# A change to a kernel

A Trainium2 kernel in raw Bass for eight cores. Each change is traced through the code before it is run; then its result is given, and at the end why.

## The inputs

From the reference program:

~~~python
D_MODEL = 2048
BATCH = 2
SEQ = 8192
DEPTH = 1
CHUNK = 128
A_HEADS = 8
A_WIDTH = D_MODEL
A_HEAD_DIM = A_WIDTH // A_HEADS
B_WIDTH = D_MODEL
CONV_WIDTH = 3
N_BRANCH = 2
DN_ALPHA = (2.0 * DEPTH) ** 0.25
DN_BETA = (8.0 * DEPTH) ** -0.25
LN_EPS = 1e-5
IN_WIDTHS = (A_WIDTH, A_WIDTH, A_WIDTH, B_WIDTH, B_WIDTH, B_WIDTH, B_WIDTH, D_MODEL, D_MODEL)
IN_COLS = 3 * A_WIDTH + 4 * B_WIDTH + N_BRANCH * D_MODEL
def setup_inputs(seed: int = 0) -> dict:
    key = jax.random.key(seed)
    ks = jax.random.split(key, 16)
    nrm = jax.random.normal
    x = nrm(ks[0], (BATCH, SEQ, D_MODEL), jnp.float32)
    w_in = nrm(ks[1], (DEPTH, D_MODEL, IN_COLS), jnp.float32) * D_MODEL ** -0.5
    b_gate = 0.02 * nrm(ks[2], (DEPTH, N_BRANCH * D_MODEL), jnp.float32)
    ln_v_g = 1.0 + 0.02 * nrm(ks[3], (DEPTH, A_WIDTH), jnp.float32)
    ln_v_b = 0.02 * nrm(ks[4], (DEPTH, A_WIDTH), jnp.float32)
    w_s = nrm(ks[5], (DEPTH, A_HEADS, CHUNK, CHUNK), jnp.float32) * (0.5 * CHUNK ** -0.5)
    b_s = 1.0 + 0.02 * nrm(ks[6], (DEPTH, A_HEADS, CHUNK), jnp.float32)
    conv_w = nrm(ks[7], (DEPTH, CONV_WIDTH, B_WIDTH), jnp.float32) * CONV_WIDTH ** -0.5
    conv_b = 0.02 * nrm(ks[8], (DEPTH, B_WIDTH), jnp.float32)
    w_oa = nrm(ks[9], (DEPTH, A_WIDTH, D_MODEL), jnp.float32) * (A_WIDTH ** -0.5 * DN_BETA)
    w_ob = nrm(ks[10], (DEPTH, B_WIDTH, D_MODEL), jnp.float32) * (B_WIDTH ** -0.5 * DN_BETA)
    w_out = nrm(ks[11], (DEPTH, D_MODEL, D_MODEL), jnp.float32) * (D_MODEL ** -0.5 * DN_BETA)
    ln_g = 1.0 + 0.02 * nrm(ks[12], (DEPTH, D_MODEL), jnp.float32)
    ln_b = 0.02 * nrm(ks[13], (DEPTH, D_MODEL), jnp.float32)
    return {"x": x, "w_in": w_in, "b_gate": b_gate, "ln_v_g": ln_v_g, "ln_v_b": ln_v_b,
            "w_s": w_s, "b_s": b_s, "conv_w": conv_w, "conv_b": conv_b,
            "w_oa": w_oa, "w_ob": w_ob, "w_out": w_out, "ln_g": ln_g, "ln_b": ln_b}
~~~

## The kernel

This version passes the check below. Parts that the changes do not touch are left out, as marked.

~~~python
import numpy as np
import concourse.bass as bass
import concourse.mybir as mybir
from concourse.bass_utils import run_bass_kernel_spmd
F32 = mybir.dt.float32
BF16 = mybir.dt.bfloat16
U8 = mybir.dt.uint8
ALU = mybir.AluOpType
AF = mybir.ActivationFunctionType
N_CORES = 8
D = 2048
KC = D // 128
SEQ = 8192
TOK = 2048
HALO = 2
LN_EPS = 1e-5
DN_ALPHA = 2.0 ** 0.25
NV = 8
NSLAB = 8 + 64 + 32
NQ = 160
NCH = TOK // 128
TILES = ((1, 1), (1, 0), (0, 1), (0, 0))
def q_u(h, tp): return 4 * h + 2 * tp
def q_z(h, tp): return 4 * h + 2 * tp + 1
def q_b(j, m, tp): return 32 + 8 * j + 2 * m + tp
def q_g(s, tp): return 96 + 2 * s + tp if s < 13 else 122 + 3 * tp + s - 13
def q_o(tp, pr, b, r): return 128 + 16 * tp + 4 * pr + 2 * b + r
def w_uz(h, m): return NV + 2 * h + m
def w_b(j, m): return NV + 16 + 4 * j + m
def w_g(s): return NV + 48 + s
def w_o(q): return NV + 64 + q - 128
SLAB_OF = [0] * NQ
SIDE_OF = [0] * NQ
# ... lines 34 to 48 left out
FIRST_Q = {w: SLAB_OF.index(w) for w in range(NV, NSLAB)}
LAST_Q = {w: NQ - 1 - SLAB_OF[::-1].index(w) for w in range(NV, NSLAB)}
V_ITEMS = [[(0, 0), (0, 1), (1, 0), (1, 1), (0, 2), (0, 3), (1, 2), (1, 3)]] + [[divmod(i, 4) for i in range(8)]] * 15
def v_head(g, hh): return 2 * (g // 4) + hh
def v_done(h): return 8 * (4 * (h // 2) + 3) + (8 if h % 2 else 4)
def mx_tiles(h, tp): return [4 * (4 * (h // 2) + 2 * tp + t) + 2 * (h % 2) + dh for t in range(2) for dh in range(2)]
LOAD_AT = {w: LAST_Q[w - 3] + 1 if w - 3 >= NV else 0 for w in range(NV + 2, NSLAB)}
SUMS_AT = {w: LAST_Q[w - 2] + 1 if w - 2 >= NV else 0 for w in range(NV + 1, NSLAB)}
W_OWN = w_g(15)
SUMS_AT[W_OWN] = FIRST_Q[W_OWN] - 1
def sums_of(w): return 2 if w == W_OWN else w % 2
DG = [(c, n) for p in range(2) for c in range(4) for n in (2 * p, 2 * p + 1)]
DG += [(c, n) for c in range(4, NCH) for n in range(4)]
NXY = 6
def build_program():
    nc = bass.Bass("TRN2", target_bir_lowering=False)
    xT_d = nc.dram_tensor("xT", [16, 128, 2048], F32, kind="ExternalInput").ap()
    xh_d = nc.dram_tensor("xh", [128, 32], F32, kind="ExternalInput").ap()
    xtok_d = nc.dram_tensor("xtok", [TOK, D], F32, kind="ExternalInput").ap()
    w_v_d = nc.dram_tensor("w_v", [8, 128, 4096], F32, kind="ExternalInput").ap()
    w_q_d = nc.dram_tensor("w_q", [64, 128, 4096], F32, kind="ExternalInput").ap()
    w_o_d = nc.dram_tensor("w_o", [16, 128, 4096], F32, kind="ExternalInput").ap()
    w_out_d = nc.dram_tensor("w_out", [4, 128, 8192], F32, kind="ExternalInput").ap()
    wsT_d = nc.dram_tensor("wsT", [128, 8 * 128], F32, kind="ExternalInput").ap()
    bs_t = nc.dram_tensor("bs", [8, 128], F32, kind="ExternalInput")
    pp_d = nc.dram_tensor("pp", [128, 128], F32, kind="ExternalInput").ap()
    lng_t = nc.dram_tensor("lng", [1, D], F32, kind="ExternalInput")
    lnb_t = nc.dram_tensor("lnb", [1, D], F32, kind="ExternalInput")
    out_d = nc.dram_tensor("out", [TOK, D], F32, kind="ExternalOutput").ap()
    mx_d = nc.dram_tensor("mx_s", [16, 128, 4, 512], F32).ap()
    y_d = nc.dram_tensor("y_s", [4, 128, 6, 8, 512], BF16).ap()
    g_d = nc.dram_tensor("g_s", [32, 128, 4, 512], F32).ap()
    wo_s = nc.dram_tensor("wo_s", [16, 128, 4096], BF16).ap()
    wf_s = nc.dram_tensor("wf_s", [4, 128, 8192], BF16).ap()
    mg_d = nc.dram_tensor("mg_s", [4, 128, 16, 512], BF16).ap()
    XB = 57344
    RAW_O = 2 * XB
    R2_O = RAW_O + 3 * 8192
    T_O = R2_O + 32768
    PP_O = T_O + 36864
    ST_O = PP_O + 576
    XH_O = ST_O + 2048
    ARENA = XH_O + 64
    assert ARENA <= 212000, ARENA
    arena = nc.alloc_sbuf_tensor("arena", [128, ARENA], U8)
    ps = nc.alloc_psum_tensor("ps", [128, 8, 512], F32)
    def view(off, nbytes, dt, pattern=None, **kw):
        v = arena[:, off:off + nbytes].bitcast(dt)
        if pattern is not None:
            v = v.rearrange(pattern, **kw)
        return v
    XR = [[view(s * XB + b * 8192, 8192, BF16, "p (k t) -> p k t", k=8) for b in range(7)] for s in range(2)]
    XRX = [[view(s * XB + b * 8192, 8192, BF16, "p (h k t) -> p k h t", h=2, k=8) for b in range(7)] for s in range(2)]
    XRF = [[view(s * XB + b * 8192, 8192, BF16) for b in range(7)] for s in range(2)]
    XTRA = [[view(R2_O + s * 16384 + b * 8192, 8192, BF16) for b in range(2)] for s in range(2)]
    def xplain(tp, par, j):
        if par == j:
            return XRF[tp][par]
        return XTRA[tp][0] if par == 0 else XTRA[tp][1]
    RAW = [view(RAW_O + i * 8192, 8192, BF16) for i in range(3)]
    SUMS_O = (R2_O, R2_O + 10240, T_O + 26624)
    SUMS = [view(o, 10240, BF16, "p (s k c) -> p s k c", s=5, k=8) for o in SUMS_O]
    SUMF = [view(o, 10240, BF16, "p (s f) -> p s f", s=5) for o in SUMS_O]
    S2 = [view(R2_O + 20480 + i * 2048, 2048, F32) for i in range(2)]
    TE = view(R2_O + 24576, 2048, F32)
    GB = view(R2_O + 26624, 2048, F32)
    GV = [view(T_O + i * 1024, 1024, F32) for i in range(12)]
    VH = [view(T_O + 12288 + i * 512, 512, BF16) for i in range(16)]
    CC = view(T_O + 20480, 8192, F32, "p (k t) -> p k t", k=16)
    WSB = view(T_O + 28672, 2048, BF16, "p (h t) -> p h t", h=8)
    MX = [view(T_O + 30720 + i * 2048, 2048, F32) for i in range(3)]
    MXB = view(T_O, 8192, F32, "p (s t) -> p s t", s=4)
    UB = view(T_O + 12288, 8192, F32, "p (s t) -> p s t", s=4)
    YS = view(T_O + 20512, 8192, BF16, "p (s t) -> p s t", s=8)
    SZ = [view(T_O + 30720 + i * 2048, 2048, F32) for i in range(2)]
    HB = [view(T_O + i * 8200, 8200, F32) for i in range(2)]
    TMP = view(T_O + 16400, 4096, F32)
    HBH = view(T_O, 16400, F32, "p (c t) -> p c t", c=2)[:, :, 0:2]
    GT = [view(T_O + i * 8192, 8192, F32, "p (s t) -> p s t", s=4) for i in range(2)]
    OG = [[view(T_O + (1 - b) * 16384 + r * 8192, 8192, F32, "p (s t) -> p s t", s=4) for r in range(2)] for b in range(2)]
    MGT = [view(o, 4096, BF16, "p (c t f) -> p c t f", c=2, t=2) for o in (T_O + 32768, R2_O + 28672)]
    WO = [view((n // 2) * XB + (n % 2) * 16384, 16384, BF16, "p (k n) -> p k n", k=KC) for n in range(4)]
    WOF = [view((n // 2) * XB + (n % 2) * 16384, 16384, BF16) for n in range(4)]
    MGS = [view(s * XB + 32768, 16384, BF16, "p (k t) -> p k t", k=KC) for s in range(2)]
    XY = [view(RAW_O + i * 8192, 8192, F32) for i in (2, 0, 3, 1, 4, 5)]
    LNG = view(T_O, 8192, F32)
    LNB = view(T_O + 8192, 8192, F32)
    PP = view(PP_O, 512, F32)
    STAT = view(ST_O, 2048, F32)
    XHS = STAT[:, 160:164]
    XHALO = view(XH_O, 64, BF16, "p (k t) -> p k t", k=KC)
    S_WSF = view(16384, 4096, F32, "p (h t) -> p h t", h=8)
    S_WSF2 = view(16384, 4096, F32)
    S_BS = view(20480, 4096, F32, "p (h t) -> p h t", h=8)
    S_ONE = view(24576, 512, F32)
    NHALF = STAT[:, 128:136]
    EPS_AP = STAT[:, 144:145]
    def pp_lnvg(dc): return PP[:, dc:dc + 1]
    def pp_lnvb(dc): return PP[:, 16 + dc:16 + dc + 1]
    def pp_convw(k, g): return PP[:, 32 + k * 16 + g:32 + k * 16 + g + 1]
    def pp_convb(g): return PP[:, 80 + g:80 + g + 1]
    def pp_bgate(i): return PP[:, 96 + i:96 + i + 1]
    def mv_of(g): return STAT[:, 32 + (g % 2) * 16:48 + (g % 2) * 16].rearrange("p (c t) -> p c t", c=8)
    def rs_of(g): return STAT[:, 64 + (g % 2) * 16:72 + (g % 2) * 16]
    def ve_of(g): return STAT[:, 96 + (g % 2) * 16:104 + (g % 2) * 16]
    def last_blocks(): return [XY[(NCH - 1) % NXY][:, n * 512:(n + 1) * 512] for n in range(4)]
    def d_base(c): return 192 + (c % 6) * 48
    def b21(q): return ps[:, 4 * (q % 2), :]
    def b12(q): return ps[:, 4 * (q % 2) + 1, :]
    def b11(q): return ps[:, 4 * (q % 2) + 2, :]
    def b22(q): return ps[:, 4 * (q % 2) + 3, :]
    def bank(q, k): return (b22, b21, b12, b11)[k](q)
    def plain(w, i, j): return RAW[w % 3].rearrange("p (j i k c) -> p j i k c", j=2, i=2, k=8)[:, j, i]
    def plainf(w, i, j): return RAW[w % 3].rearrange("p (j i f) -> p j i f", j=2, i=2)[:, j, i]
    s_wc = nc.alloc_semaphore("s_wc")
    s_set = nc.alloc_semaphore("s_set")
    s_setp = nc.alloc_semaphore("s_setp")
    s_ones = nc.alloc_semaphore("s_ones")
    s_tri = nc.alloc_semaphore("s_tri")
    s_pp = nc.alloc_semaphore("s_pp")
    s_wsd = nc.alloc_semaphore("s_wsd")
    s_bsd = nc.alloc_semaphore("s_bsd")
    s_xh = nc.alloc_semaphore("s_xh")
    s_x = [nc.alloc_semaphore("s_x%d" % i) for i in range(8)]
    s_raw = [nc.alloc_semaphore("s_raw%d" % i) for i in range(3)]
    s_v = nc.alloc_semaphore("s_v")
    s_gv = nc.alloc_semaphore("s_gv")
    s_dv = nc.alloc_semaphore("s_dv")
    s_rs = nc.alloc_semaphore("s_rs")
    s_mp = nc.alloc_semaphore("s_mp")
    s_mx = nc.alloc_semaphore("s_mx")
    s_mxs = [nc.alloc_semaphore("s_mxs%d" % i) for i in range(3)]
    s_xs = nc.alloc_semaphore("s_xs")
    s_ws = nc.alloc_semaphore("s_ws")
    s_q = nc.alloc_semaphore("s_q")
    s_st = nc.alloc_semaphore("s_st")
    s_s2 = nc.alloc_semaphore("s_s2")
    s_con = nc.alloc_semaphore("s_con")
    s_mxl = nc.alloc_semaphore("s_mxl")
    s_um = nc.alloc_semaphore("s_um")
    s_y = nc.alloc_semaphore("s_y")
    s_yn = nc.alloc_semaphore("s_yn")
    s_y2 = nc.alloc_semaphore("s_y2")
    s_ys = nc.alloc_semaphore("s_ys")
    s_hp = nc.alloc_semaphore("s_hp")
    s_ha = nc.alloc_semaphore("s_ha")
    s_hd = nc.alloc_semaphore("s_hd")
    s_tm = nc.alloc_semaphore("s_tm")
    s_cv = nc.alloc_semaphore("s_cv")
    s_gs = [nc.alloc_semaphore("s_gs%d" % i) for i in range(2)]
    s_yb = [[nc.alloc_semaphore("s_yb%d_%d" % (s, b)) for b in range(7)] for s in range(2)]
    s_og = [[[nc.alloc_semaphore("s_og%d_%d_%d" % (b, r, k)) for k in range(4)] for r in range(2)] for b in range(2)]
    s_mg = nc.alloc_semaphore("s_mg")
    s_ms = [[nc.alloc_semaphore("s_ms%d_%d" % (r, t)) for t in range(2)] for r in range(2)]
    s_wo = [nc.alloc_semaphore("s_wo%d" % i) for i in range(4)]
    s_ml = [nc.alloc_semaphore("s_ml%d" % i) for i in range(2)]
    s_ln = nc.alloc_semaphore("s_ln")
    s_xy = [nc.alloc_semaphore("s_xy%d" % i) for i in range(NXY)]
    s_d = nc.alloc_semaphore("s_d")
    s_res = nc.alloc_semaphore("s_res")
    s_bn = nc.alloc_semaphore("s_bn")
    s_ag = nc.alloc_semaphore("s_ag")
    s_sd = nc.alloc_semaphore("s_sd")
    s_rc = nc.alloc_semaphore("s_rc")
    s_nm = nc.alloc_semaphore("s_nm")
    s_lg = nc.alloc_semaphore("s_lg")
    s_lz = nc.alloc_semaphore("s_lz")
    s_lb = nc.alloc_semaphore("s_lb")
    s_out = [nc.alloc_semaphore("s_out%d" % i) for i in range(NXY)]
    def dv_st(g, c): return 25 * g + 2 * c + 1
    def dv_mv(g, c): return 25 * g + 2 * c + 2
    def dv_ve(g): return 25 * g + 17
    def dv_vh(g, c): return 25 * g + 18 + c
    def y_uz(h, tp): return 2 * h + tp
    def y_b(j, tp): return 16 + 2 * j + tp
    def run_pe(e):
        def raw(w):
            e.wait_ge(s_raw[w % 3], 16 * (w // 3 + 1))
        def product(out, lhs, rhs, more=False):
            for k in range(8):
                m = e.matmul(out, lhs[:, k], rhs[:, k], start=(k == 0 and not more), stop=(k == 7), skip_group_check=more)
            m.then_inc(s_q, 1)
        def v_group(g):
            tp, t = divmod(g % 4, 2)
            for i, (hh, c) in enumerate(V_ITEMS[g]):
                n = 8 * g + i
                h = v_head(g, hh)
                wv = RAW[h % 3].rearrange("p (k c) -> p k c", k=KC)
                if c == 0:
                    raw(h)
                if g < 4 and hh == 0 and c % 2 == 0:
                    e.wait_ge(s_x[2 * g + c // 2], 32)
                if n >= 4:
                    e.wait_ge(s_gv, n - 3)
                for k in range(KC):
                    xk = xplain(tp, k % 2, t).rearrange("p (h k t) -> p h k t", h=2, k=8)
                    m = e.matmul(ps[:, n % 4, 0:256], xk[:, c // 2, k // 2, (c % 2) * 128:(c % 2 + 1) * 128], wv[:, k, :],
                                 start=(k == 0), stop=(k == KC - 1))
                m.then_inc(s_v, 1)
        def mix(g):
            for i in range(4):
                hh, dh = divmod(i, 2)
                h = v_head(g, hh)
                e.wait_ge(s_dv, dv_vh(g, V_ITEMS[g].index((hh, 3))))
                if g > 0:
                    e.wait_ge(s_mx, 4 * (g - 1) + i + 1)
                else:
                    e.wait_ge(s_set, 18)
                for c4 in range(4):
                    m = e.matmul(ps[:, 4 + i, c4 * 128:(c4 + 1) * 128], VH[(g % 2) * 8 + hh * 4 + c4][:, dh * 128:(dh + 1) * 128],
                                 WSB[:, h, :], start=True, stop=True)
                m.then_inc(s_mp, 1)
        def halo_rows(q, w):
            for i in range(2):
                for k in range(KC):
                    m = e.matmul(b22(q)[:, 2 * i:2 * i + 2], plain(w, i, k % 2)[:, k // 2, :], XHALO[:, k, :], start=(k == 0), stop=(k == KC - 1))
            m.then_inc(s_hp, 1)
        def quad(q):
            w, s = SLAB_OF[q], SIDE_OF[q]
            j, ph = divmod(q - 32, 8)
            first_halo = 32 <= q < 96 and ph == 0
            second_halo = 32 <= q < 96 and ph == 2
            ysrc = 16 * ((q - 128) // 16 + 1) if q >= 128 else 0
            mov = XR[s] if q >= 128 else XRX[s]
            raw(w)
            e.wait_ge(s_ws, 5 * (w - NV) + 1)
            if q == 0:
                e.wait_ge(s_xs, 10)
            if first_halo or second_halo:
                if j == 0 and first_halo:
                    e.wait_ge(s_xh, 16)
                e.wait_ge(s_con, 4 * (q - 2) + 1)
                halo_rows(q, w)
            if q >= 2:
                e.wait_ge(s_con, 4 * (q - 2) + 2)
            else:
                e.wait_ge(s_gv, 125) if q == 0 else e.wait_ge(s_mx, 61)
            if ysrc:
                e.wait_ge(s_yb[s][0], ysrc)
            product(b21(q), SUMS[sums_of(w)][:, 1], mov[0])
            if q >= 2:
                e.wait_ge(s_con, 4 * (q - 2) + 3)
            else:
                e.wait_ge(s_gv, 126) if q == 0 else e.wait_ge(s_mx, 62)
            if ysrc:
                e.wait_ge(s_yb[s][3], ysrc)
            product(b12(q), plain(w, 0, 0), mov[3])
# ... lines 296 to 330 left out
        for half in range(2):
            e.matmul(ps[:, 4 + half, :], S_ONE, S_WSF2[:, half * 512:(half + 1) * 512], start=True, stop=True).then_inc(s_setp, 1)
        for g in range(1, 16):
            v_group(g)
# ... lines 335 to 339 left out
        for dg, (c, n) in enumerate(DG):
            tb = c // 4
            if c == 0 or (c % 4 == 0 and n == 0):
                e.wait_ge(s_ml[tb % 2], 16 * (tb // 2 + 1))
                if c == 0:
# ... lines 345 to 349 left out
            for k in range(KC):
                m = e.matmul(ps[:, dg % 8, :], MGS[tb % 2][:, k, (c % 4) * 128:(c % 4 + 1) * 128], WO[n][:, k, :],
                             start=(k == 0), stop=(k == KC - 1))
            m.then_inc(s_d, 1)
    def run_act(e):
        def second(q):
            e.wait_ge(s_q, 7 * q + 1)
            if q >= 2:
                e.wait_ge(s_st, 6 * (q - 2) + 1)
            e.activation(out=S2[q % 2], in_=b21(q), func=AF.Copy).then_inc(s_s2, 1)
        def tile_done(q, k):
            e.wait_ge(s_st, 6 * q + (3, 4, 5, 6)[k])
        def store_mg(u, r, t):
            tp, pr = divmod(u, 4)
            ee = 2 * pr + r
            e.wait_ge(s_mg, 4 * (2 * u + r) + (3 if t else 4))
            e.dma_start(out=mg_d[tp * 2 + t][:, 2 * ee:2 * ee + 2, :], in_=MGT[r][:, :, t, :]).then_inc(s_ms[r][t], 16)
        def last_tap(j, tp, c):
            cv = 2 * (2 * j + tp) + 1 - c
            e.wait_ge(s_con, 4 * q_b(j, 1, tp) + (2 if c else 4))
            e.wait_ge(s_cv, 2 * cv)
            e.activation(out=TMP, in_=HB[c][:, 2 + tp * 1024:1026 + tp * 1024], func=AF.Identity,
                         bias=pp_convb(2 * j + c), scale=pp_convw(2, 2 * j + c)).then_inc(s_tm, 1)
        for n in range(128):
            e.wait_ge(s_v, n + 1)
            if n >= 12:
                e.wait_ge(s_dv, dv_vh((n - 12) // 8, (n - 12) % 8))
            e.activation(out=GV[n % 12], in_=ps[:, n % 4, 0:256], func=AF.Gelu_apprx_tanh).then_inc(s_gv, 1)
        for h in range(8):
            for tp in range(2):
# ... lines 380 to 416 left out
                    last_tap(j, 0, 0)
                last_tap(j, tp, 1)
            second(q_b(j, 2, 0))
            last_tap(j, 1, 0)
            second(q_b(j, 2, 1))
            for tp in range(2):
                n = y_b(j, tp)
                q = q_b(j, 3, tp)
                second(q)
                for k in range(4):
                    tile_done(q, k)
                    e.wait_ge(s_y, 4 * n + k - 1)
                    e.activation(out=SZ[k % 2], in_=bank(q, k), func=AF.Silu).then_inc(s_con, 1)
        for q in range(96, 128):
            s = SLAB_OF[q] - w_g(0)
            i = q - 96
            second(q)
            for k, (c, t) in enumerate(TILES):
                tile_done(q, k)
                if k == 0:
                    e.wait_ge(s_y, 128)
                    e.wait_ge(s_gs[i % 2], 16 * (i // 2))
                e.activation(out=GT[i % 2][:, 2 * c + t, :], in_=bank(q, k), func=AF.Sigmoid,
                             bias=pp_bgate((s % 2) * 16 + (s // 2) * 2 + c)).then_inc(s_con, 1)
        for q in range(128, NQ):
            second(q)
            if q > 130 and (q - 1) // 2 % 2:
                u, r = (q - 129) // 4, (q - 1) % 2
                for t in (1, 0):
                    store_mg(u, r, t)
        for t in (1, 0):
            store_mg(7, 1, t)
        for c in range(NCH):
            so = d_base(c)
            e.wait_ge(s_ag, c + 1)
            if c >= 6:
                e.wait_ge(s_rc, 2 * (c - 6) + 1)
            e.activation(out=STAT[:, so + 28:so + 29], in_=STAT[:, so + 25:so + 26], func=AF.Sqrt, bias=EPS_AP).then_inc(s_sd, 1)
            e.wait_ge(s_rc, 2 * c + 2)
            for blk in [XY[c % NXY]] if c < NCH - 1 else last_blocks():
                e.activation(out=blk, in_=blk, func=AF.Identity, bias=STAT[:, so + 31:so + 32],
                             scale=STAT[:, so + 30:so + 31]).then_inc(s_nm, 1)
        for n in (1, 3):
            e.wait_ge(s_lz, n + 1)
            e.dma_start(out=out_d[(NCH - 1) * 128:, n * 512:(n + 1) * 512], in_=last_blocks()[n]).then_inc(s_out[(NCH - 1) % NXY], 16)
    def run_dve(e):
        def xsum(tp, b):
            i, j, op = {2: ((0, 0), (1, 1), ALU.add), 3: ((0, 1), (1, 1), ALU.subtract), 4: ((1, 0), (0, 0), ALU.subtract),
                        5: ((0, 0), (0, 1), ALU.add), 6: ((1, 0), (1, 1), ALU.add)}[b]
            for t in range(4):
                e.wait_ge(s_x[tp * 4 + t], 32)
            e.tensor_tensor(out=XRF[tp][b], in0=xplain(tp, *i), in1=xplain(tp, *j), op=op).then_inc(s_xs, 1)
        def wsum(w, i):
            k, (ai, aj), (bi, bj), op, used = ((1, (1, 0), (1, 1), ALU.add, 1), (0, (0, 0), (1, 1), ALU.add, 3),
                                               (3, (1, 0), (0, 0), ALU.subtract, 4), (2, (0, 0), (0, 1), ALU.add, 6),
                                               (4, (0, 1), (1, 1), ALU.subtract, 7))[i]
            if i == 0:
                e.wait_ge(s_raw[w % 3], 16 * (w // 3 + 1))
            if w == NV:
                e.wait_ge(s_v, 8 * 14)
            elif w == NV + 1:
                e.wait_ge(s_v, 128)
            elif w == W_OWN:
                e.wait_ge(s_ys, 16 * 32)
            else:
                e.wait_ge(s_q, 7 * LAST_Q[w - 2] + used)
            e.tensor_tensor(out=SUMF[sums_of(w)][:, k], in0=plainf(w, ai, aj), in1=plainf(w, bi, bj), op=op).then_inc(s_ws, 1)
        def begin(q):
            for w in range(NV + 1, NSLAB):
                if SUMS_AT[w] == q:
                    for i in range(5):
                        wsum(w, i)
        def t32(q):
            e.wait_ge(s_s2, q + 1)
            e.wait_ge(s_q, 7 * q + 2)
            e.tensor_tensor(out=TE, in0=b12(q), in1=S2[q % 2], op=ALU.subtract).then_inc(s_st, 1)
        def t321(q):
            e.wait_ge(s_st, 6 * q + 1)
            e.wait_ge(s_q, 7 * q + 3)
            e.tensor_tensor(out=TE, in0=TE, in1=b11(q), op=ALU.add).then_inc(s_st, 1)
        def d22(q):
            e.wait_ge(s_st, 6 * q + 2)
            e.wait_ge(s_q, 7 * q + 4)
            e.tensor_tensor(out=b22(q), in0=TE, in1=b22(q), op=ALU.add).then_inc(s_st, 1)
        def c22(q):
            t32(q)
            t321(q)
            d22(q)
        def g21(q):
            e.wait_ge(s_q, 7 * q + 5)
            e.tensor_tensor(out=GB, in0=TE, in1=b21(q), op=ALU.add).then_inc(s_st, 1)
        def g12(q):
            e.wait_ge(s_st, 6 * q + 4)
            e.wait_ge(s_q, 7 * q + 6)
            e.tensor_tensor(out=GB, in0=GB, in1=b12(q), op=ALU.subtract).then_inc(s_st, 1)
        def c11(q):
            e.wait_ge(s_st, 6 * q + 5)
            e.wait_ge(s_q, 7 * q + 7)
            e.tensor_tensor(out=b11(q), in0=GB, in1=b11(q), op=ALU.add).then_inc(s_st, 1)
        def mix_out(g, tiles):
            for i in tiles:
                n = 4 * g + i
                dc = 2 * v_head(g, i // 2) + i % 2
                e.wait_ge(s_mp, n + 1)
                if n >= 3:
                    e.wait_ge(s_mxs[n % 3], 16 * (n // 3))
                e.scalar_tensor_tensor(out=MX[n % 3].rearrange("p (c t) -> p c t", c=4),
                                       in0=ps[:, 4 + i, :].rearrange("p (c t) -> p c t", c=4), scalar=pp_lnvg(dc),
                                       in1=CC[:, dc, :].unsqueeze(1).broadcast_to([128, 4, 128]),
                                       op0=ALU.mult, op1=ALU.add).then_inc(s_mx, 1)
        def y_slot(k): return (1, 7, 6, 0)[k]
        def y_tile(n, k, qz, a):
            e.wait_ge(s_con, 4 * qz + k + 1)
            if k == 0 and n > 0:
                e.wait_ge(s_ys, 16 * n)
            e.tensor_tensor(out=YS[:, y_slot(k), :], in0=a, in1=SZ[k % 2], op=ALU.mult).then_inc(s_y, 1)
        def y_sums(n):
            e.wait_ge(s_y, 4 * n + 4)
            e.tensor_tensor(out=YS[:, 2, :], in0=YS[:, 6, :], in1=YS[:, 1, :], op=ALU.subtract).then_inc(s_yn, 1)
            e.tensor_tensor(out=YS[:, 3, :], in0=YS[:, 7, :], in1=YS[:, 0, :], op=ALU.subtract).then_inc(s_yn, 1)
            e.tensor_tensor(out=YS[:, 4, :], in0=YS[:, 0, :], in1=YS[:, 6, :], op=ALU.add).then_inc(s_yn, 1)
            e.tensor_tensor(out=YS[:, 5, :], in0=YS[:, 7, :], in1=YS[:, 1, :], op=ALU.add).then_inc(s_yn, 1)
        def y_sum11(br, tp, q):
            for b in range(2):
                e.wait_ge(s_yb[br][b], 16 * (tp + 1))
            e.wait_ge(s_q, 7 * q + 3)
            e.tensor_tensor(out=XRF[br][2], in0=XRF[br][0], in1=XRF[br][1], op=ALU.add).then_inc(s_y2, 1)
        def conv_of(j, tp, c): return 2 * (2 * j + tp) + 1 - c
        def conv1(j, tp, c):
            cv, o = conv_of(j, tp, c), tp * 1024
            e.wait_ge(s_tm, cv + 1)
            if tp == 0:
                e.wait_ge(s_hd, j + 1)
            e.scalar_tensor_tensor(out=TMP, in0=HB[c][:, o + 1:o + 1025], scalar=pp_convw(1, 2 * j + c), in1=TMP,
                                   op0=ALU.mult, op1=ALU.add).then_inc(s_cv, 1)
        def conv0(j, tp, c):
            cv, o = conv_of(j, tp, c), tp * 1024
            e.wait_ge(s_cv, 2 * cv + 1)
            e.scalar_tensor_tensor(out=HB[c][:, o:o + 1024], in0=HB[c][:, o:o + 1024], scalar=pp_convw(0, 2 * j + c), in1=TMP,
                                   op0=ALU.mult, op1=ALU.add).then_inc(s_cv, 1)
# ... lines 557 to 559 left out
        for g in range(16):
            MV, RS, VE = mv_of(g), rs_of(g), ve_of(g)
# ... lines 562 to 573 left out
            if g >= 2:
                e.wait_ge(s_mp, 4 * (g - 1))
            for c, (hh, c4) in enumerate(V_ITEMS[g]):
                e.tensor_scalar(out=VH[(g % 2) * 8 + hh * 4 + c4], in0=GV[(8 * g + c) % 12], scalar1=MV[:, c, 0:1], scalar2=RS[:, c:c + 1],
                                op0=ALU.subtract, op1=ALU.mult).then_inc(s_dv, 1)
            if g > 0:
                mix_out(g - 1, (3,))
            if g == 0:
# ... lines 582 to 586 left out
                for dc in range(16):
                    h = dc // 2
                    e.scalar_tensor_tensor(out=CC[:, dc, :], in0=ps[:, 4 + h // 4, (h % 4) * 128:(h % 4 + 1) * 128], scalar=pp_lnvb(dc),
                                           in1=S_BS[:, h, :], op0=ALU.mult, op1=ALU.add).then_inc(s_set, 1)
                e.wait_ge(s_set, 18)
# ... lines 592 to 596 left out
        for h in range(8):
            for tp in range(2):
# ... lines 599 to 616 left out
                for k, (c, t) in enumerate(TILES):
                    e.wait_ge(s_um, 4 * n + k + 1)
                    y_tile(n, k, q, UB[:, 2 * c + t, :])
                    if k == 0:
                        g12(q)
                    elif k == 1:
                        c11(q)
                y_sums(n)
        def h_tile(j, tp, k):
            c, t = TILES[k]
            q = q_b(j, 1, tp)
            hb = HB[c][:, 2 + tp * 1024 + t * 512:514 + tp * 1024 + t * 512]
            if k == 0:
                e.wait_ge(s_con, 4 * q_b(j, 0, tp) + 4)
            e.wait_ge(s_st, 6 * q + 3 + k)
            e.tensor_tensor(out=hb, in0=hb, in1=bank(q, k), op=ALU.mult).then_inc(s_con, 1)
        def bb_tile(j, tp, k):
            c, t = TILES[k]
            q = q_b(j, 2, tp)
            cvt = HB[c][:, tp * 1024 + t * 512:512 + tp * 1024 + t * 512]
            e.wait_ge(s_st, 6 * q + 3 + k)
            e.wait_ge(s_cv, 4 * (2 * j + tp) + (2 if c else 4))
            e.tensor_tensor(out=cvt, in0=cvt, in1=bank(q, k), op=ALU.mult).then_inc(s_con, 1)
        def yb_tile(j, tp, k):
            c, t = TILES[k]
            e.wait_ge(s_con, 4 * q_b(j, 2, tp) + k + 1)
            y_tile(y_b(j, tp), k, q_b(j, 3, tp), HB[c][:, tp * 1024 + t * 512:512 + tp * 1024 + t * 512])
# ... lines 644 to 753 left out
        for q in range(128, NQ):
# ... lines 755 to 760 left out
            for k, (c, t) in enumerate(TILES):
                if k == 1:
                    g21(q)
                elif k == 2:
                    g12(q)
                elif k == 3:
                    c11(q)
                e.wait_ge(s_st, 6 * q + 3 + k)
                e.wait_ge(s_og[b][r][k], 16 * (u + 1))
                og = OG[b][r][:, 2 * c + t, :]
                e.tensor_tensor(out=og, in0=og, in1=bank(q, k), op=ALU.mult).then_inc(s_con, 1)
        def scale_shift(c):
            so = d_base(c)
            e.wait_ge(s_sd, c + 1)
            e.reciprocal(out=STAT[:, so + 30:so + 31], in_=STAT[:, so + 28:so + 29]).then_inc(s_rc, 1)
            e.wait_ge(s_rc, 2 * c + 1)
            e.scalar_tensor_tensor(out=STAT[:, so + 31:so + 32], in0=STAT[:, so + 24:so + 25], scalar=-1.0,
                                   in1=STAT[:, so + 30:so + 31], op0=ALU.mult, op1=ALU.mult).then_inc(s_rc, 1)
        def gain(c):
            if c == 0:
                e.wait_ge(s_ln, 32)
            e.wait_ge(s_nm, c + 1)
            e.tensor_tensor(out=XY[c % NXY], in0=XY[c % NXY], in1=LNG, op=ALU.mult).then_inc(s_lg, 1)
        closed = []
        for dg, (c, n) in enumerate(DG):
            so = d_base(c)
            blk = XY[c % NXY][:, n * 512:(n + 1) * 512]
            e.wait_ge(s_xy[c % NXY], 16 * (c // NXY + 1))
            e.wait_ge(s_d, dg + 1)
            e.scalar_tensor_tensor(out=blk, in0=blk, scalar=float(DN_ALPHA), in1=ps[:, dg % 8, :], op0=ALU.mult,
                                   op1=ALU.add).then_inc(s_res, 1)
            e.wait_ge(s_res, dg + 1)
            if c >= 6 and n == 0:
                e.wait_ge(s_nm, c - 5)
            e.bn_stats(out=STAT[:, so + n * 6:so + (n + 1) * 6], in_=blk).then_inc(s_bn, 1)
            if closed and n in (0, 2) and closed[-1][1] == 0:
                scale_shift(closed[-1][0])
                closed[-1][1] = 1
            elif closed and n in (1, 3) and closed[-1][1] == 1:
                gain(closed[-1][0])
                closed[-1][1] = 2
            if n == 3:
                e.wait_ge(s_bn, dg + 1)
                e.bn_aggr(out=STAT[:, so + 24:so + 26], in_=STAT[:, so:so + 24]).then_inc(s_ag, 1)
                closed.append([c, 0])
        scale_shift(NCH - 1)
        for n, blk in enumerate(last_blocks()):
            e.wait_ge(s_nm, NCH + n)
            e.tensor_tensor(out=blk, in0=blk, in1=LNG[:, n * 512:(n + 1) * 512], op=ALU.mult).then_inc(s_lg, 1)
            e.wait_ge(s_lg, NCH + n)
            e.tensor_tensor(out=blk, in0=blk, in1=LNB[:, n * 512:(n + 1) * 512], op=ALU.add).then_inc(s_lz, 1)
    def run_pool(e):
        def load_slab(w):
            if w == NV + 64:
                e.wait_ge(s_wc, 16 * 24)
            src = w_v_d[w] if w < NV else w_q_d[w - NV] if w < NV + 64 else wo_s[(w - NV - 64) % 16]
            e.dma_start(out=RAW[w % 3], in_=src).then_inc(s_raw[w % 3], 16)
        def load_x(tp, j, half):
            for par in range(2):
                dst = xplain(tp, par, j)[:, half * 2048:(half + 1) * 2048]
                src = xT_d[((tp * 2 + j) * 2 + half) * 2 + par]
                e.dma_start(out=dst, in_=src).then_inc(s_x[tp * 4 + j * 2 + half], 16)
        def begin(q):
            for w in range(NV + 2, NSLAB):
                if LOAD_AT[w] == q:
                    if w == NV + 2:
                        e.wait_ge(s_v, 128)
                    else:
                        e.wait_ge(s_q, 7 * (LAST_Q[w - 3] + 1))
                    load_slab(w)
        load_slab(0)
        load_x(0, 0, 0)
        load_slab(1)
        load_x(0, 0, 1)
        load_x(0, 1, 0)
        load_x(0, 1, 1)
        load_x(1, 0, 0)
        load_x(1, 0, 1)
        load_x(1, 1, 0)
        load_x(1, 1, 1)
        load_slab(2)
        e.dma_start(out=XHALO, in_=xh_d.rearrange("p (k t) -> p k t", k=KC)).then_inc(s_xh, 16)
        e.wait_ge(s_wsd, 16)
        e.affine_select(out=S_WSF, in_=S_WSF, pattern=[[0, 8], [1, 128]], compare_op=ALU.is_ge, fill=0.0, base=0,
                        channel_multiplier=-1).then_inc(s_tri, 1)
        for g in range(16):
            for w in range(3, NV + 2):
                if (v_done(w - 3) - 1) // 8 == g:
                    e.wait_ge(s_v, v_done(w - 3))
                    load_slab(w)
            e.wait_ge(s_dv, dv_ve(g))
            e.tensor_tensor(out=rs_of(g), in0=ve_of(g), in1=NHALF[:, 0:8], op=ALU.pow).then_inc(s_rs, 1)
        for h in range(8):
            for tp in range(2):
                n = y_uz(h, tp)
                q = q_u(h, tp)
                begin(q)
                e.wait_ge(s_mxl, 16 * (n + 1))
                for k, (c, t) in enumerate(TILES):
                    u = UB[:, 2 * c + t, :]
                    e.wait_ge(s_con, 4 * q + k + 1)
                    e.tensor_tensor(out=u, in0=u, in1=MXB[:, 2 * c + t, :], op=ALU.mult).then_inc(s_um, 1)
                begin(q + 1)
        for q in range(32, 128):
            begin(q)
            if 34 <= q < 82 and q % 2 == 0:
                i = (q - 34) // 2
                e.wait_ge(s_q, 7 * q)
                if i < 16:
                    e.dma_start(out=wo_s[i], in_=w_o_d[i]).then_inc(s_wc, 16)
                else:
                    n, half = divmod(i - 16, 2)
                    e.dma_start(out=wf_s[n][:, half * 4096:(half + 1) * 4096],
                                in_=w_out_d[n][:, half * 4096:(half + 1) * 4096]).then_inc(s_wc, 16)
        for q in range(128, NQ):
            u, b, r = (q - 128) // 4, (q // 2) % 2, q % 2
            begin(q)
            if q == 158:
                e.wait_ge(s_q, 7 * 158)
                for n in range(2):
                    e.dma_start(out=WOF[n], in_=wf_s[n]).then_inc(s_wo[n], 16)
            if b == 1:
                for k, (c, t) in enumerate(TILES):
                    e.wait_ge(s_con, 4 * q + k + 1)
                    if k < 2 and u > 0:
                        e.wait_ge(s_ms[r][t], 16 * u)
                    e.tensor_tensor(out=MGT[r][:, c, t, :], in0=OG[0][r][:, 2 * c + t, :], in1=OG[1][r][:, 2 * c + t, :],
                                    op=ALU.add).then_inc(s_mg, 1)
        e.wait_ge(s_q, 7 * NQ)
        for n in range(2, 4):
            e.dma_start(out=WOF[n], in_=wf_s[n]).then_inc(s_wo[n], 16)
        e.wait_ge(s_ln, 32)
        for c in range(NCH - 1):
            e.wait_ge(s_lg, c + 1)
            e.tensor_tensor(out=XY[c % NXY], in0=XY[c % NXY], in1=LNB, op=ALU.add).then_inc(s_lb, 1)
    def run_sp(e):
        e.dma_start(out=PP, in_=pp_d).then_inc(s_pp, 16)
        e.wait_ge(s_x[0], 32)
        e.dma_start(out=S_WSF, in_=wsT_d.rearrange("p (h t) -> p h t", h=8)).then_inc(s_wsd, 16)
        e.dma_start(out=S_BS, in_=bass.AP(bs_t, 0, [[0, 128], [128, 8], [1, 128]])).then_inc(s_bsd, 16)
        def store_mx(g):
            tp, t = divmod(g % 4, 2)
            for i in range(4):
                n = 4 * g + i
                e.wait_ge(s_mx, n + 1)
                e.dma_start(out=mx_d[y_uz(v_head(g, i // 2), tp)][:, 2 * (i % 2) + t, :], in_=MX[n % 3]).then_inc(s_mxs[n % 3], 16)
        def load_mx(n):
            h, tp = divmod(n, 2)
            for i in mx_tiles(h, tp):
                e.wait_ge(s_mxs[i % 3], 16 * (i // 3 + 1))
            if n > 0:
                e.wait_ge(s_um, 4 * n)
            else:
                e.wait_ge(s_dv, dv_vh(15, 7))
            e.dma_start(out=MXB, in_=mx_d[n]).then_inc(s_mxl, 16)
        def store_y(n):
            e.wait_ge(s_yn, 4 * (n + 1))
            br, m = divmod(n, 16)
            i, tp = divmod(m, 2)
            e.dma_start(out=y_d[br * 2 + tp][:, :, i, :], in_=YS[:, 0:6, :]).then_inc(s_ys, 16)
        def gate_at(w, ee, tp): return q_g(2 * ee + w, tp) - 96
        Y_ORDER = ((0, 1), (3, 2), (5, 4), (1, 6), (4, 5), (6, 7))
        def load_y(br, tp, q, at):
            b, used = Y_ORDER[at]
            e.wait_ge(s_ys, 16 * (16 * br + 14 + tp + 1))
            e.wait_ge(s_q, 7 * q + used)
            e.dma_start(out=XR[br][b], in_=y_d[br * 2 + tp][:, b if b < 2 else b - 1]).then_inc(s_yb[br][b], 16)
        def load_og(b, r, k, u):
            tp, pr = divmod(u, 4)
            c, t = TILES[k]
            i = gate_at(b, 2 * pr + r, tp)
            e.wait_ge(s_gs[i % 2], 16 * (i // 2 + 1))
            e.dma_start(out=OG[b][r][:, 2 * c + t], in_=g_d[i][:, 2 * c + t]).then_inc(s_og[b][r][k], 16)
        def load_xy(c):
            e.dma_start(out=XY[c % NXY], in_=xtok_d[c * 128:(c + 1) * 128, :]).then_inc(s_xy[c % NXY], 16)
        for g in range(15):
            store_mx(g)
        load_mx(0)
        store_mx(15)
        for n in range(16):
            if n < 15:
                load_mx(n + 1)
            store_y(n)
        for n in range(16, 32):
            store_y(n)
        for q in range(96, 128):
            i = q - 96
            e.wait_ge(s_con, 4 * q + 4)
# ... lines 949 to 971 left out
        for u in range(8):
# ... lines 973 to 985 left out
            for r in range(2):
                for k in range(4):
                    e.wait_ge(s_mg, 4 * (2 * u + r) + k + 1)
                    load_og(0, r, k, u + 1)
                if u == 3 and r == 0:
                    load_y(1, 1, 143, 0)
                    load_y(1, 1, 143, 1)
                elif u == 3:
                    for at in range(2, 6):
                        load_y(1, 1, 143, at)
# ... lines 996 to 1030 left out
        def _(e):
            run_pe(e)
        @block.scalar
        def _(e):
            run_act(e)
        @block.vector
        def _(e):
            run_dve(e)
        @block.gpsimd
        def _(e):
            run_pool(e)
        @block.sync
        def _(e):
            run_sp(e)
    return nc
_NC_CACHE = {}
def _get_program():
    if "nc" not in _NC_CACHE:
        _NC_CACHE["nc"] = build_program()
    return _NC_CACHE["nc"]
def _prepare(x, w_in, b_gate, ln_v_g, ln_v_b, w_s, b_s, conv_w, conv_b, w_oa, w_ob, w_out, ln_g, ln_b,
             cores=range(N_CORES)):
    x = np.asarray(x, dtype=np.float32)
    f = lambda a: np.ascontiguousarray(np.asarray(a, dtype=np.float32))
    w_in0 = f(w_in[0])
    w_v = f(w_in0[:, D:2 * D].reshape(16, 128, 8, 256).transpose(2, 1, 0, 3)).reshape(8, 128, 4096)
    def quad_slabs(w):
        return w.reshape(8, 2, 128, -1, 2, 128).transpose(3, 2, 1, 4, 0, 5).reshape(-1, 128, 4096)
    parts = [quad_slabs(w_in0[:, m * D:(m + 1) * D]) for m in range(9)]
    w_q = [parts[m][h] for h in range(8) for m in (0, 2)]
    w_q += [parts[3 + m][j] for j in range(8) for m in range(4)]
    w_q += [parts[7 + s % 2][s // 2] for s in range(16)]
    w_q = f(np.stack(w_q))
    oa, ob = quad_slabs(f(w_oa[0])), quad_slabs(f(w_ob[0]))
    w_o = f(np.stack([(oa, ob)[b][2 * pr + r] for pr in range(4) for b in range(2) for r in range(2)]))
    w_out0 = f(f(w_out[0]).reshape(16, 128, 4, 512).transpose(2, 1, 0, 3)).reshape(4, 128, 8192)
    wsT = f(np.transpose(np.asarray(w_s[0], np.float32), (2, 0, 1)).reshape(128, 8 * 128))
    bs = f(b_s[0])
    pp = np.zeros((128, 128), np.float32)
    pp[:, 0:16] = np.asarray(ln_v_g[0], np.float32).reshape(16, 128).T
    pp[:, 16:32] = np.asarray(ln_v_b[0], np.float32).reshape(16, 128).T
    cw = np.asarray(conv_w[0], np.float32)
    for k in range(3):
        pp[:, 32 + k * 16:48 + k * 16] = cw[k].reshape(16, 128).T
    pp[:, 80:96] = np.asarray(conv_b[0], np.float32).reshape(16, 128).T
    pp[:, 96:128] = np.asarray(b_gate[0], np.float32).reshape(32, 128).T
    lng = f(np.asarray(ln_g[0], np.float32).reshape(1, D))
    lnb = f(np.asarray(ln_b[0], np.float32).reshape(1, D))
    in_maps = []
    for c in cores:
        b = c // (SEQ // TOK)
        s0 = (c % (SEQ // TOK)) * TOK
        xs = x[b, s0:s0 + TOK, :]
        xT = f(xs.reshape(8, 256, 8, 2, 128).transpose(0, 3, 4, 2, 1)).reshape(16, 128, 2048)
        xh = np.zeros((128, 16, HALO), np.float32)
        if s0 > 0:
            xh[:] = x[b, s0 - HALO:s0, :].reshape(HALO, 16, 128).transpose(2, 1, 0)
        in_maps.append({
            "xT": xT, "xh": xh.reshape(128, 32), "xtok": np.ascontiguousarray(xs), "w_v": w_v, "w_q": w_q, "w_o": w_o,
            "w_out": w_out0, "wsT": wsT, "bs": bs, "pp": pp, "lng": lng, "lnb": lnb,
        })
    return in_maps
def kernel(x, w_in, b_gate, ln_v_g, ln_v_b, w_s, b_s, conv_w, conv_b, w_oa, w_ob, w_out, ln_g, ln_b):
    in_maps = _prepare(x, w_in, b_gate, ln_v_g, ln_v_b, w_s, b_s, conv_w, conv_b, w_oa, w_ob, w_out, ln_g, ln_b)
    nc = _get_program()
    res = run_bass_kernel_spmd(nc, in_maps, core_ids=list(range(N_CORES)))
    out = np.empty((2, SEQ, D), np.float32)
    for c in range(N_CORES):
        b = c // (SEQ // TOK)
        s0 = (c % (SEQ // TOK)) * TOK
        out[b, s0:s0 + TOK, :] = res.results[c]["out"]
    return out
~~~

## The check

Each version is built for the chip and then run in the instruction-level simulator with its race detector on. The run must end, and the outputs must be finite and agree with the reference within bounds. A version can fail by a data race, a semaphore race, a deadlock, NaN or inf, wrong values, a read of memory that it has not written, or a refusal by the build. The simulator fills memory that was never written with NaN and refuses most reads of bytes that still belong to an earlier tile.

## Change 1, to the kernel above

~~~diff
--- before.py
+++ after.py
@@ -98,7 +98,7 @@
             v = v.rearrange(pattern, **kw)
         return v
     XR = [[view(s * XB + b * 8192, 8192, BF16, "p (k t) -> p k t", k=8) for b in range(7)] for s in range(2)]
-    XRX = [[view(s * XB + b * 8192, 8192, BF16, "p (h k t) -> p k h t", h=2, k=8) for b in range(7)] for s in range(2)]
+    XRX = [[view(s * XB + b * 8192, 8192, BF16, "p (h k t) -> p k h t", h=4, k=8) for b in range(7)] for s in range(2)]
     XRF = [[view(s * XB + b * 8192, 8192, BF16) for b in range(7)] for s in range(2)]
     XTRA = [[view(R2_O + s * 16384 + b * 8192, 8192, BF16) for b in range(2)] for s in range(2)]
     def xplain(tp, par, j):
@@ -169,6 +169,7 @@
     s_wsd = nc.alloc_semaphore("s_wsd")
     s_bsd = nc.alloc_semaphore("s_bsd")
     s_xh = nc.alloc_semaphore("s_xh")
+    s_xc = [nc.alloc_semaphore("s_xc%d" % i) for i in range(4)]
     s_x = [nc.alloc_semaphore("s_x%d" % i) for i in range(8)]
     s_raw = [nc.alloc_semaphore("s_raw%d" % i) for i in range(3)]
     s_v = nc.alloc_semaphore("s_v")
@@ -236,13 +237,15 @@
                 wv = RAW[h % 3].rearrange("p (k c) -> p k c", k=KC)
                 if c == 0:
                     raw(h)
-                if g < 4 and hh == 0 and c % 2 == 0:
+                if g == 0 and hh == 0:
+                    e.wait_ge(s_xc[c], 32)
+                elif g < 4 and hh == 0 and c % 2 == 0:
                     e.wait_ge(s_x[2 * g + c // 2], 32)
                 if n >= 4:
                     e.wait_ge(s_gv, n - 3)
                 for k in range(KC):
-                    xk = xplain(tp, k % 2, t).rearrange("p (h k t) -> p h k t", h=2, k=8)
-                    m = e.matmul(ps[:, n % 4, 0:256], xk[:, c // 2, k // 2, (c % 2) * 128:(c % 2 + 1) * 128], wv[:, k, :],
+                    xk = xplain(tp, k % 2, t).rearrange("p (h k t) -> p h k t", h=4, k=8)
+                    m = e.matmul(ps[:, n % 4, 0:256], xk[:, c, k // 2, :], wv[:, k, :],
                                  start=(k == 0), stop=(k == KC - 1))
                 m.then_inc(s_v, 1)
         def mix(g):
@@ -464,7 +467,10 @@
             i, j, op = {2: ((0, 0), (1, 1), ALU.add), 3: ((0, 1), (1, 1), ALU.subtract), 4: ((1, 0), (0, 0), ALU.subtract),
                         5: ((0, 0), (0, 1), ALU.add), 6: ((1, 0), (1, 1), ALU.add)}[b]
             for t in range(4):
-                e.wait_ge(s_x[tp * 4 + t], 32)
+                if tp == 0:
+                    e.wait_ge(s_xc[t], 32)
+                if tp * 4 + t >= 2:
+                    e.wait_ge(s_x[tp * 4 + t], 32)
             e.tensor_tensor(out=XRF[tp][b], in0=xplain(tp, *i), in1=xplain(tp, *j), op=op).then_inc(s_xs, 1)
         def wsum(w, i):
             k, (ai, aj), (bi, bj), op, used = ((1, (1, 0), (1, 1), ALU.add, 1), (0, (0, 0), (1, 1), ALU.add, 3),
@@ -815,6 +821,10 @@
                 e.wait_ge(s_wc, 16 * 24)
             src = w_v_d[w] if w < NV else w_q_d[w - NV] if w < NV + 64 else wo_s[(w - NV - 64) % 16]
             e.dma_start(out=RAW[w % 3], in_=src).then_inc(s_raw[w % 3], 16)
+        def load_xc(c):
+            for par in range(2):
+                e.dma_start(out=xplain(0, par, 0)[:, c * 1024:(c + 1) * 1024],
+                            in_=xT_d[(c // 2) * 2 + par][:, (c % 2) * 1024:(c % 2 + 1) * 1024]).then_inc(s_xc[c], 16)
         def load_x(tp, j, half):
             for par in range(2):
                 dst = xplain(tp, par, j)[:, half * 2048:(half + 1) * 2048]
@@ -829,9 +839,11 @@
                         e.wait_ge(s_q, 7 * (LAST_Q[w - 3] + 1))
                     load_slab(w)
         load_slab(0)
-        load_x(0, 0, 0)
+        load_xc(0)
+        load_xc(1)
         load_slab(1)
-        load_x(0, 0, 1)
+        load_xc(2)
+        load_xc(3)
         load_x(0, 1, 0)
         load_x(0, 1, 1)
         load_x(1, 0, 0)
@@ -895,7 +907,7 @@
             e.tensor_tensor(out=XY[c % NXY], in0=XY[c % NXY], in1=LNB, op=ALU.add).then_inc(s_lb, 1)
     def run_sp(e):
         e.dma_start(out=PP, in_=pp_d).then_inc(s_pp, 16)
-        e.wait_ge(s_x[0], 32)
+        e.wait_ge(s_xc[0], 32)
         e.dma_start(out=S_WSF, in_=wsT_d.rearrange("p (h t) -> p h t", h=8)).then_inc(s_wsd, 16)
         e.dma_start(out=S_BS, in_=bass.AP(bs_t, 0, [[0, 128], [128, 8], [1, 128]])).then_inc(s_bsd, 16)
         def store_mx(g):
@@ -1081,7 +1093,7 @@
         b = c // (SEQ // TOK)
         s0 = (c % (SEQ // TOK)) * TOK
         xs = x[b, s0:s0 + TOK, :]
-        xT = f(xs.reshape(8, 256, 8, 2, 128).transpose(0, 3, 4, 2, 1)).reshape(16, 128, 2048)
+        xT = f(xs.reshape(8, 2, 128, 8, 2, 128).transpose(0, 4, 5, 1, 3, 2)).reshape(16, 128, 2048)
         xh = np.zeros((128, 16, HALO), np.float32)
         if s0 > 0:
             xh[:] = x[b, s0 - HALO:s0, :].reshape(HALO, 16, 128).transpose(2, 1, 0)
~~~

### Trace

1. The diff, in order.
   - `XRX`: `h=2` becomes `h=4`, so t goes from 256 to 128.
   - New list `s_xc`, four semaphores.
   - `v_group`: group 0 waits on `s_xc[c]`, and the stationary view is cut with `h=4`.
   - `xsum`: waits on `s_xc[0..3]` for tp 0, and on `s_x` only from index 2 up.
   - Pool: new `load_xc(c)`; four calls replace `load_x(0, 0, 0)` and `load_x(0, 0, 1)`.
   - SP: the first wait moves from `s_x[0]` to `s_xc[0]`.
   - Host: `xT` is laid out anew.

2. Host layout. `xs.reshape(8, 2, 128, 8, 2, 128)` has axes (block, c, token, kk, par, p), and 8·2·128 = 2048 on both the token and the feature side. `transpose(0, 4, 5, 1, 3, 2)` gives (block, par, p, c, kk, token). The first two axes make row block*2+par. The free index is c*1024 + kk*128 + token, 2048 in all, so the declared shape [16, 128, 2048] holds. The old free index was kk*256 + token. Every reader of these bytes must therefore change together.

3. `load_x` after the change. It copies whole 2048-element rows to `half*2048`. A 4096-element block then holds (half, c, kk, token), which is (h, k, t) with h = 2*half + c in 0..3, k = 8 and t = 128. That is the `h=4` view exactly. The row index `((tp * 2 + j) * 2 + half) * 2 + par` still selects 256-token block (tp*2+j)*2+half.

4. `load_xc`. For c = 0, par = 0: destination `xplain(0, 0, 0)[:, 0:1024]`, which is XRF[0][0], and source `xT_d[0][:, 0:1024]`. For c = 1: destination 1024:2048, source row 0, columns 1024:2048. For c = 2: destination 2048:3072, source row (2//2)*2+0 = 2, columns 0:1024. For c = 3, par = 1: destination `xplain(0, 1, 0)`, which is XTRA[0][1], columns 3072:4096, source row 3, columns 1024:2048. The old calls read rows 0, 1 for half 0 and 2, 3 for half 1. The same rows land at the same places, and the eight pieces cover both blocks without overlap. The copies cast F32 to BF16 from gpsimd; the Trainium skill's DMA page ties casting to that queue, so the issuer is legal.

5. Does `v_group` pick the right tokens and features? `xk[:, c, k // 2, :]` starts at c*1024 + (k//2)*128, length 128, in the block of parity k % 2. Feature chunk kk*256 + par*128 + p with kk = k//2, par = k%2 equals k*128 + p, which pairs with `wv[:, k, :]`. Tokens are c*128.. of the 512-token block, as in the old `c // 2` and `(c % 2) * 128` cut. k = 15, c = 3: offset 3072 + 896 = 3968, ending at 4096, in bounds. The stationary operand stays 128 by 128 with unit step.

6. The moving operand in the quads. `mov[0][:, k]` is now [128, 4, 128] with steps 1024 and 1; before it was [128, 2, 256] with steps 2048 and 1. Both stream 512 elements, matching a 512-column fp32 output of one 2 KiB bank. Column h*128+t is token h*128+t in the block, so the output token order is the old one, and the conv's shifts and the `xtok` residual still line up. Later dims are element steps inside the partition, which the skill's SBUF page allows. The largest offset is 3*1024 + 7*128 + 127 = 4095, inside the block. For q >= 128 `mov` is `XR`, untouched, since y is written separately in its own layout.

7. The sums. `xsum` adds XRF and XTRA blocks elementwise over the flat 4096. All four operands of each tp carry the (h, k, t) order of step 3, so XRF[tp][2..6] carry it too and `XRX` reads them properly. A mixed layout between a `load_xc` block and a `load_x` block would break this; step 4 shows none. The halo comes from `xh`, whose host code is unchanged.

8. Group 0's waits. `V_ITEMS[0]` runs (0,0), (0,1), (1,0), (1,1), (0,2), (0,3), (1,2), (1,3). Every head-0 item waits for `s_xc[c] >= 32` with c = 0, 1, 2, 3; each head-1 item reuses a chunk that head 0 already waited for. Two copies post 16 each, and 32 is the full total, so neither copy's partial count can satisfy the wait. This meets the skill's warning about two DMAs sharing a semaphore, since no third increment exists. The guard `if g == 0 and hh == 0` sends head-1 items to the `elif`, where `hh == 0` is false.

9. Later groups. g = 1 waits on s_x[2] and s_x[3]; g = 2 on s_x[4], s_x[5]; g = 3 on s_x[6], s_x[7]. `load_x(0, 1, 0)` posts index 2 and `load_x(1, 1, 1)` posts 7. Groups 4 to 15 reread blocks the PE has already waited for.

10. Is anything still waiting on s_x[0] or s_x[1], which nobody increments now? In `xsum` with tp 0, t = 0 and 1 give indices 0 and 1, excluded by `tp * 4 + t >= 2`; t = 2, 3 and all of tp 1 keep their waits. The SP wait was moved. In `v_group` group 0 was moved and the least index left is 2. No other printed line names them. Parts of `quad`, `run_pe`, `run_act` and `run_sp` are left out, so nothing is claimed there.

11. Does `xsum` see all writes? For tp 0 it waits for `s_xc[0]` to `s_xc[3]` plus s_x[2] and s_x[3], covering XRF[0][0], XRF[0][1] and both XTRA[0] blocks. For tp 1 it waits for 4 to 7. No reader is uncovered among the printed lines.

12. SP's earlier start. `e.wait_ge(s_xc[0], 32)` now releases the `S_WSF` load after only chunk 0. Could that load hit a copy in flight? `S_WSF` is at bytes 16384 to 20480 and `S_BS` at 20480 to 24576, in the XRF[0][2] region. The x copies for tp 0 write bytes 0 to 16384 and the R2 area; tp 1's start at 57344. They are disjoint, so the smaller wait exposes nothing.

13. Progress. Pool issues slab 0, chunks 0 and 1, slab 1, chunks 2 and 3 and the rest with no wait between them. Its first wait is `s_wsd`, whose load SP issues after `s_xc[0]`, already posted by issued copies. No cycle appears. The semaphores come to about 116 with the four new ones, below the 256 on the core, of which some are reserved, and no arena space is added.

14. Weighing. No fault is met in the printed lines. The riskiest new access is the PE's read of chunk 3 of block (0, 0), item (0,3) of group 0; `e.wait_ge(s_xc[c], 32)` against the two posts in `load_xc(3)` closes it. The layout change is carried by the host, both views and the loads alike. The remaining risk is a left-out line still waiting on s_x[0] or s_x[1]. The forecast is that the check is passed.

Verdict before the run: it passes the check (chance of passing: 94 in 100).

### Result

The version passed the check. It also gave the right result on a Trainium2 chip.

## Why change 1 passed

A near version deadlocked:

~~~text
DeadlockException: Deadlock detected!
simulate(): machine quiescent with 5 timeline(s) still parked — deadlock:
  Core 0: SP is stuck at I-24965 (EventSemaphore, just before kernel.py:911): s_x0 (Sem113) is 0 and must be >= 32. Nothing found on this core adds to it.
  Core 0: ACT is stuck at I-15417 (EventSemaphore, just before kernel.py:380): s_v (Sem124) is 8 and must be >= 9. PE I-206 (Matmult, kernel.py:248) would add 1, but comes 22 instructions after I-184, where PE is stuck; 119 more instructions would add to it.
[cut]
~~~

From that version to this one:

~~~diff
--- before.py
+++ after.py
@@ -908,5 +908,5 @@
     def run_sp(e):
         e.dma_start(out=PP, in_=pp_d).then_inc(s_pp, 16)
-        e.wait_ge(s_x[0], 32)
+        e.wait_ge(s_xc[0], 32)
         e.dma_start(out=S_WSF, in_=wsT_d.rearrange("p (h t) -> p h t", h=8)).then_inc(s_wsd, 16)
         e.dma_start(out=S_BS, in_=bass.AP(bs_t, 0, [[0, 128], [128, 8], [1, 128]])).then_inc(s_bsd, 16)
~~~

Change 1 deletes the only increments of `s_x[0]` and `s_x[1]`: `load_x(0, 0, 0)` and `load_x(0, 0, 1)` give way to `load_xc`, which posts `s_xc[0]` to `s_xc[3]`. A wait left on the old names could never be met. The printed waits are all moved: `v_group` takes `s_xc[c]` in group 0, `xsum` skips indices below 2, and SP takes `e.wait_ge(s_xc[0], 32)`, met by two copies of 16.

The near version differs only in that last line. It kept `e.wait_ge(s_x[0], 32)`, and its message says that `s_x0` is 0, must reach 32, and that nothing adds to it. SP therefore never loads `S_WSF`, and Pool stays at `e.wait_ge(s_wsd, 16)`, before its triangle select. `s_v` stops at 8, the end of group 0. PE is parked at I-184, likely a setup wait on that select's result; the line is left out.

The other risk was the layout. The host's new `transpose(0, 4, 5, 1, 3, 2)`, both `h=4` views and every load agree on (chunk, k, token), so products and sums meet the same tokens. The earlier SP start is harmless: `S_WSF` and `S_BS` lie at bytes 16384 to 24576, apart from the x copies.

The trace in hindsight. The forecast was right. Steps 10 and 13 decided it: no printed wait is left on `s_x[0]` or `s_x[1]`, and SP's load follows a count that issued copies post. Steps 2 to 7 closed the layout, and step 12 the earlier SP load. Recounted, the semaphores are 116, the largest moving offset 3*1024 + 7*128 + 127 = 4095, and the copies per `s_xc` semaphore two, giving 32. Step 10 left open whether an omitted line still waits on the two dead semaphores; the completed run settles that none does. The chip run is a separate result, and it too was right.

To carry over. When a change moves the first loads to new semaphores, search every engine for waits on the old names, including a wait that only delays an unrelated load, and check that the host layout and all views of those bytes change together.
